# A change to a kernel

A Trainium2 kernel in Tile. Each change is traced through the code before it is run; then its result is given, and at the end why.

## The inputs

From the reference program:

~~~python
D_MODEL = 2048
BATCH = 1
SEQ = 512
DEPTH = 1
CTX_LEN = 256
GRID_W = 64
N_DIR = 2
MIX_WIDTH = D_MODEL
GLA_HEADS = 4
GLA_WIDTH = MIX_WIDTH // 2
GLA_DV = GLA_WIDTH // GLA_HEADS
GLA_DK = GLA_DV // 2
GLA_LR = 16
GLA_NORMALIZER = 16.0
MLSTM_HEADS = 4
MLSTM_WIDTH = MIX_WIDTH - GLA_WIDTH
MLSTM_DV = MLSTM_WIDTH // MLSTM_HEADS
MLSTM_DK = MLSTM_DV // 2
CHUNK = 64
D_FF = 128 * ((8 * D_MODEL // 3 + 127) // 128)
CONV_K = 3
EPS = 1e-6
PROJ_SIZES = (GLA_HEADS * GLA_DK, GLA_HEADS * GLA_DK, GLA_WIDTH, GLA_WIDTH, GLA_LR,
              MLSTM_HEADS * MLSTM_DK, MLSTM_HEADS * MLSTM_DK, MLSTM_WIDTH, MLSTM_WIDTH,
              N_DIR * 2 * MLSTM_HEADS)
PROJ_WIDTH = sum(PROJ_SIZES)
PROJ_SPLITS = tuple(int(s) for s in np.cumsum(PROJ_SIZES)[:-1])
kernel_name = 'hymba_gla_mlstm_convffn_prefix_block'
_drawn_inputs = setup_inputs
def setup_inputs(seed: int = 0) -> dict:
    key = jax.random.key(seed)
    ks = jax.random.split(key, 20)
    f32 = jnp.float32
    L = DEPTH
    def nrm(k, shape, s):
        return jax.random.normal(k, shape, f32) * s
    gate_base = jnp.array([0.0, 3.0], f32)[None, None, :, None]
    return {
        'x': nrm(ks[0], (BATCH, SEQ, D_MODEL), 1.0),
        'c': nrm(ks[1], (BATCH, D_MODEL), 1.0),
        'ctx': nrm(ks[2], (BATCH, CTX_LEN, D_MODEL), 1.0),
        'c_ctx': nrm(ks[3], (D_MODEL,), 1.0),
        'w_mod': nrm(ks[4], (L, D_MODEL, 6 * D_MODEL), D_MODEL ** -0.5),
        'b_mod': nrm(ks[5], (L, 6 * D_MODEL), 0.01),
        'g_norm1': 1.0 + nrm(ks[6], (L, D_MODEL), 0.05),
        'g_norm2': 1.0 + nrm(ks[7], (L, D_MODEL), 0.05),
        'w_in': nrm(ks[8], (L, D_MODEL, PROJ_WIDTH), D_MODEL ** -0.5),
        'gla_w_lr': nrm(ks[9], (L, N_DIR, GLA_LR, GLA_HEADS * GLA_DK), GLA_LR ** -0.5),
        'gla_b_lr': nrm(ks[10], (L, N_DIR, GLA_HEADS * GLA_DK), 0.1),
        'mlstm_b_gate': gate_base + nrm(ks[11], (L, N_DIR, 2, MLSTM_HEADS), 0.1),
        'gla_g_norm': 1.0 + nrm(ks[12], (L, GLA_DV), 0.05),
        'mlstm_g_norm': 1.0 + nrm(ks[13], (L, MLSTM_DV), 0.05),
        'w_out': nrm(ks[14], (L, MIX_WIDTH, D_MODEL), MIX_WIDTH ** -0.5),
        'w_up': nrm(ks[15], (L, D_MODEL, 2 * D_FF), D_MODEL ** -0.5),
        'conv_w': nrm(ks[16], (L, CONV_K, CONV_K, D_FF), 1.0 / CONV_K),
        'conv_b': nrm(ks[17], (L, D_FF), 0.01),
        'w_down': nrm(ks[18], (L, D_FF, D_MODEL), D_FF ** -0.5),
        'g_final': 1.0 + nrm(ks[19], (D_MODEL,), 0.05),
    }
def setup_inputs(seed=0):
    import zlib
    import numpy as np
    out = dict(_drawn_inputs(seed))
    spreads = {}
    factors = {'b_mod': 2.802,
     'gla_b_lr': 2.848,
     'gla_g_norm': 3.113,
     'mlstm_g_norm': 4.485,
     'conv_b': 21.515}
    for name, (base, spread) in spreads.items():
        noise = np.random.default_rng([zlib.crc32(name.encode()), seed]).standard_normal(out[name].shape)
        drawn = base * np.exp(spread * noise) if base else spread * noise
        out[name] = __import__('jax').numpy.asarray(drawn.astype(out[name].dtype))
    for name, factor in factors.items():
        out[name] = (out[name] * factor).astype(out[name].dtype)
    return out
~~~

## The kernel

This version passes the check below. Parts that the changes do not touch are left out, as marked.

~~~python
from contextlib import ExitStack
import numpy as np
import concourse.bacc as bacc
import concourse.bass as bass
import concourse.tile as tile
from concourse import mybir
from concourse._compat import with_exitstack
from concourse.bass_utils import run_bass_kernel_spmd
F32 = mybir.dt.float32
F32R = mybir.dt.float32r
U8 = mybir.dt.uint8
AF = mybir.ActivationFunctionType
ALU = mybir.AluOpType
PSUM = bass.MemoryType.PSUM
P = 128
HW = 256
D = 2048
KT = D // P
KP = KT // 2
T = 512
TJ = T // P
TC = 256
CJ = TC // P
H = 4
DK = 128
DV = 256
ROWS, GW = 8, 64
FF = 5504
NF = FF // P
EPS = 1e-6
SCALE = DK ** -0.5
DECAY = 1.0 / 16.0
LEVELS = [1, 2, 4, 8, 16, 32, 64]
QUADS = [3] + [4] * 10
NQ = len(QUADS)
GLA_COLS = {"q": 0, "k": 512, "v": 1024, "g": 2048, "lr": 3072}
ML_COLS = {"q": 3088, "k": 3600, "v": 4112, "g": 5136, "lr": 6160}
C_ID, C_LS, C_US, C_SEG = (P * i for i in range(4))
C_SA = C_SEG + T
C_ONE = C_SA + 96
C_LO = C_ONE + 1
C_END = C_LO + 64
def constants():
    c = np.zeros((P, C_END), np.float32)
    i = np.arange(P)
    c[:, C_ID : C_ID + P] = np.eye(P)
    c[:, C_LS : C_LS + P] = i[:, None] > i[None, :]
    c[:, C_US : C_US + P] = i[:, None] < i[None, :]
    c[:, C_SEG : C_SEG + T] = np.arange(T) % P > 0
    c[:, C_SA : C_SA + 96] = i[:, None] % 32 == np.arange(96)[None, :] % 32
    c[:, C_ONE] = 1.0
    c[64:96, C_LO] = -1.0
    c[32:64, C_LO + 1] = c[97, C_LO + 1] = -1.0
    return c
def picks():
    c = np.zeros((96, P), np.float32)
    for t in range(2):
        for d in range(2):
            for r in range(4):
                c[[16 + 8 * d + 4 * t + r, 80 + 8 * d + 4 * t + r], 36 * t + 32 * d + r] = 1.0
    c[0:36, 72:108] = np.eye(36)
    return c
def masks():
    m = np.zeros((P, len(LEVELS), P), np.float32)
    a, z = np.arange(P)[:, None], np.arange(P)[None, :]
    for n, b in enumerate(LEVELS):
        m[:, n, :] = (a // (2 * b) == z // (2 * b)) & (a // b != z // b)
    return m
@with_exitstack
def block_kernel(ctx: ExitStack, tc: tile.TileContext, a: dict, out: bass.AP):
    nc = tc.nc
    V, S, G, PE = nc.vector, nc.scalar, nc.gpsimd, nc.tensor
    def pool(stack, name, bufs=1, space=None, waits="pool"):
        if space is None:
            return stack.enter_context(tc.tile_pool(name=name, bufs=bufs, reuse_waits=waits))
        return stack.enter_context(tc.tile_pool(name=name, bufs=bufs, space=space, reuse_waits=waits))
    def sub(o, x, y):
        V.tensor_tensor(out=o, in0=x, in1=y, op=ALU.subtract)
    def mul(o, x, y):
        V.tensor_tensor(out=o, in0=x, in1=y, op=ALU.mult)
    def add(o, x, y):
        V.tensor_tensor(out=o, in0=x, in1=y, op=ALU.add)
    cast = [None]
    def split(hi, lo, x):
        cast[0] = S.copy(hi, x).ins
        return V.tensor_tensor(out=lo, in0=x, in1=hi.bitcast(F32), op=ALU.subtract).ins
    pinned = [False]
    def mm(*args, **kw):
        ins = PE.matmul(*args, **kw)
        if pinned[0]:
            tc.keep_in_program_order(ins)
    def tr(*args):
        ins = PE.transpose(*args)
        if pinned[0]:
            tc.keep_in_program_order(ins)
    def mm3(o, ah, al, bh, bl, start, stop, **kw):
        mm(o, ah, bh, start=start, stop=False, **kw)
        mm(o, ah, bl, start=False, stop=False, **kw)
        mm(o, al, bh, start=False, stop=stop, **kw)
    keep = pool(ctx, "keep")
    cst = keep.tile([P, C_END], F32, name="cst")
    cols = keep.tile([P, 148], F32, name="cols")
    msk = keep.tile([P, len(LEVELS), P], U8, name="msk")
    mtot = keep.tile([P, 128], F32, name="mtot")
    eps = keep.tile([P, 128], F32, name="eps")[:, 0:1]
    modc = {n: keep.tile([P, KT], F32, name=f"mod{n}") for n in (2, 3, 4, 5)}
# ... lines 107 to 120 left out
    banks8 = []
    def cc(off, n=P, p=P):
        return cst[0:p, off : off + n]
    ident = cc(C_ID)
# ... lines 125 to 127 left out
    def acc(name, shape=(P, T)):
        return (banks8[0] if banks8 else psA).tile(list(shape), F32, name=name, tag="acc")
    def psb(name, shape=(P, T)):
        return banks8[0].tile(list(shape), F32, name=name, tag="acc") if banks8 else \
            psB.tile(list(shape), F32, name=name, tag="psb")
    def ytile(k, name, shape=(P, T), dtype=F32):
        return yp.tile(list(shape), dtype, name=name, tag=f"y{k}")
    def acttile(k, part, name):
        return actp.tile([P, T], F32R, name=name, tag=f"a{part}{k}")
    def mean_rsqrt(s, n, v, t, o):
        S.activation(t, s, AF.Ln, scale=1.0 / n, bias=eps[0 : s.shape[0], :])
        V.tensor_scalar(out=v, in0=s, scalar1=1.0 / n, scalar2=EPS, op0=ALU.mult, op1=ALU.add)
        S.activation(o, t, AF.Exp, scale=-0.5)
        V.scalar_tensor_tensor(out=t, in0=o, scalar=-0.5, in1=o, op0=ALU.mult, op1=ALU.mult)
        mul(t, t, v)
        V.scalar_tensor_tensor(out=o, in0=t, scalar=1.5, in1=o, op0=ALU.add, op1=ALU.mult)
# ... lines 144 to 146 left out
    def fill():
        credit[0] += rate[0]
        while credit[0] >= 1:
            credit[0] -= 1
            if fillers:
                fillers.pop(0)()
    def load_raw(src, name, n=2, w=512):
        raw = wts[0].tile([P, n, w], F32, name=f"raw_{name}", tag="raw")
        nc.sync.dma_start(raw, src)
        return raw
    def split_new(x, name, shape, at=1):
        hi = wts[at].tile([P, *shape], F32R, name=f"hi_{name}", tag=f"hi{at}")
        lo = wts[at + 1].tile([P, *shape], F32R, name=f"lo_{name}", tag=f"lo{at}")
        parted[0] = split(hi, lo, x)
        return hi, lo
    def load_split(src, name, n=2, w=512):
        raw = load_raw(src, name, n, w)
        with tc.high_priority():
            parts = split_new(raw, name, (n, w))
        fill()
        return parts
    def behind(queue):
        stack = ExitStack()
        for ins in queue:
            stack.enter_context(tc.issue_after(ins))
        return stack
    def load_sums(src, name, queue=()):
        x = load_raw(src, name).rearrange("p a (b c) -> p (a b) c", c=HW)
        s = wts[5].tile([P, 4, HW], F32, name=f"sum_{name}", tag="sum")
        with tc.high_priority(), behind(queue):
            plain = split_new(x[:, 0:3, :], f"a{name}", (3, HW), 3)
            add(s[:, 0:2, :], x[:, 0:3:2, :], x[:, 3:4, :].to_broadcast([P, 2, HW]))
            add(s[:, 2, :], s[:, 1, :], x[:, 0, :])
            add(s[:, 3, :], s[:, 2, :], x[:, 1, :])
            sums = split_new(s, f"b{name}", (4, HW))
        return plain, sums
    def unit_steps(src, name, xh, xl, accs, late=False, rates=None):
# ... lines 184 to 200 left out
    def unit(src, name, xh, xl, n=4, late=False, rates=None):
        accs = [acc(f"{name}_{i}") for i in range(n)]
        for _ in unit_steps(src, name, xh, xl, accs, late, rates):
            pass
        return accs
    def weave(stages, steps):
        debt = 0.0
        for need in stages:
            debt += need
            while debt > 0:
                took = next(steps, None)
                if took is None:
                    debt = 0.0
                    break
                debt -= took
    def mod_load(region, n):
        raws = []
        for q in range(4):
            raws.append((wraw if q == 3 else mraw).tile([P, 4, 256], F32, name=f"raw_m{region}_{n}_{q}", tag="raw"))
            nc.sync.dma_start(raws[q], a["w_mod1"][8 * region + n, q])
        return raws
    def mod_rows(region, n, raws):
        bank = psb(f"ps_m{region}_{n}")
        ps = bank[:, 0:256]
        for q in range(4):
            for g in range(4):
                mm(ps[32 * g : 32 * g + 32, :], cact[:, 4 * q + g, :], raws[q][:, g, :],
                   start=(q == 0), stop=(q == 3), skip_group_check=True)
        rows = tmp.tile([P, 256], F32, name=f"rows_m{region}_{n}", tag="rows")
        with tc.high_priority():
            S.copy(rows, ps)
        return bank, rows
# ... lines 233 to 245 left out
    def mod_tile(name):
        if mod_raw:
            return mod_raw[-1].tile([P, 2, T], F32, name=name, tag="raw")
        mod_turn[0] ^= 1
        return wtile(name, ("sc", "qi")[mod_turn[0]], 2, T)
    def mod_chunk(region, k, i):
        name = f"m{region}_{k}_{i}"
        raw = mod_tile(f"raw_{name}")
        nc.sync.dma_start(raw, a["w_mod2"][i, region - 2, k])
        x = raw.rearrange("p a b -> p (a b)")
        at = 2 * (KT * (region - 2) + k) + i
        with tc.issue_after(parted[0]):
            V.scalar_tensor_tensor(out=x, in0=x, scalar=1.0, in1=crow[0], op0=ALU.mult, op1=ALU.mult,
                                   accum_out=mtot[:, at : at + 1])
    def mod_end(region):
        o = modc[region]
        m = mtot[:, 2 * KT * (region - 2) : 2 * KT * (region - 1)].rearrange("p (k i) -> p k i", i=2)
        add(o, m[:, :, 0], m[:, :, 1])
        add(o, o, bmod[:, 16 * region : 16 * region + 16])
        if region == 4:
            V.scalar_tensor_tensor(out=o, in0=o, scalar=1.0, in1=gn2, op0=ALU.add, op1=ALU.mult)
    def mod_row(i):
        crow[0] = accp.tile([P, KP * P], F32, name=f"crow{i}", tag="sums")
        nc.gpsimd.dma_start(crow[0], bass.AP(crow_d.tensor, crow_d.offset + KP * P * i, [[0, P], [1, KP * P]]))
    def mod_fillers(regions):
        fillers.append(lambda: mod_row(0))
        for i in range(2):
            for region in regions:
                fillers.extend(lambda r=region, k=k, i=i: mod_chunk(r, k, i) for k in range(KT))
                if i:
                    fillers.append(lambda r=region: mod_end(r))
            if i == 0:
                fillers.extend([lambda: mod_row(1)] + [lambda: None] * 4)
    def project_chunk(kp, wh, wl, o, g, first=0, last=KT - 1):
        ks = list(enumerate((2 * kp, 2 * kp + 1)))
        if g < 2:
# ... lines 282 to 294 left out
    BANKS = [(P, T)] * 2 + [(P, 2, DV)] * 2 + [(P, DK + DV)] * 2
    def project_steps(h, banks):
        for kp in range(KP):
            rate[0] = 1.25 if h > H else 0
            wh, wl = load_split(a["w_heads"][h, kp], f"h{h}_{kp}")
            for g in range(6):
                project_chunk(kp, wh, wl, banks[g], g)
                yield (1.36, 1.36, 1.44, 1.44, 1.04, 1.04)[g]
    def early_group(kp, g, w, sums):
        ps = psb(f"a1_{kp}_{g}", BANKS[g])
        project_chunk(kp, *w, ps, g, 2 * kp, 2 * kp + 1)
        o = old = sums[g]
        if g < 4 and kp in (0, EARLY):
            pl, tag = (actp, f"ah{KT - 4 + g}") if kp == 0 else (yp, f"y{4 + g}")
            o = sums[g] = pl.tile(list(BANKS[g]), F32, name=f"e{kp}_{g}", tag=tag)
# ... lines 310 to 315 left out
    def early_pair(w, sums):
        (wh, wl), ps = w, [psb(f"a1_0_{g}", BANKS[g]) for g in range(2)]
        for n, (ws, xs) in enumerate(((wh, hx[0]), (wl, hx[0]), (wh, hx[1]))):
            for k in range(2):
                for g in range(2):
                    mm(ps[g], ws[:, k, P * g : P * g + P], xs[k], start=(n == 0 and k == 0), stop=(n == 2 and k == 1))
        for g in range(2):
            sums[g] = actp.tile(list(BANKS[g]), F32, name=f"e0_{g}", tag=f"ah{KT - 4 + g}")
            with tc.high_priority():
                S.activation(sums[g], ps[g], AF.Copy, scale=SCALE if g == 0 else 1.0)
    early_both = []
    def project_first():
        banks = [acc(f"a0_{g}", BANKS[g]) for g in range(6)]
        both = accp.tile([P, CJ, T], F32, name="e0_c", tag="sums")
        early_both.append(both)
        sums = [None] * 4 + [both[:, j, 0 : DK + DV] for j in range(CJ)]
# ... lines 332 to 340 left out
        for _ in range(8):
# ... lines 342 to 395 left out
    glr = states.tile([98, T + TC], F32R, name="glr")
    acol = states.tile([P, 2, CJ + TJ, H], F32, name="acol")
    thr = states.tile([P, 2, TJ, H], F32, name="thr")
    gcol = states.tile([P, 2, TJ, H], F32, name="gcol")
    wc = states.tile([P, 2, CJ + 2 * TJ - 2, H], F32, name="wc")
    pick = states.tile([96, 128], F32R, name="pick")
    negg = [states.tile([36, T], F32R, name=f"neg{p}") for p in "hl"]
    bg = states.tile([36, 24], F32, name="bg")[:, 0:2]
    accp = pool(st_h, "accp")
    dram = ctx.enter_context(tc.tile_pool(name="dram", bufs=1, space=bass.MemoryType.DRAM))
    crow_d = dram.tile([KT, P], F32, name="crow_d", tag="crow")
# ... lines 407 to 410 left out
    EARLY = 4
# ... lines 412 to 415 left out
    wsm = xp.tile([P, KT, 32], F32, name="wsm")
    cact = xp.tile([P, KT, 32], F32, name="cact")
    cv = xp.tile([P, 32], F32, name="cv")
    ce = xp.tile([P, 32], F32, name="ce")
    bp1 = xp.tile([P, KT], F32, name="bp1")
    scol = xp.tile([P, KT, 2], F32, name="scol")
    shcol = xp.tile([P, KT, 2], F32, name="shcol")
    rstd = xp.tile([P, T + TC], F32, name="rstd")
# ... lines 424 to 427 left out
    xcp = [actp.tile([P, 2, TC], F32, name=f"xc{j}", tag=f"al{KT // 2 + j}") for j in range(KT // 2)]
# ... lines 429 to 439 left out
    def stream_rstd(xs, o, name, n):
        tot = xp.tile([P, T], F32, name=f"sq_{name}", tag="sqs")
        for k, x in enumerate(xs):
            sq = tot if k == 0 else tmp.tile([P, T], F32, name=f"sq_{name}{k}", tag="sq")
# ... lines 444 to 446 left out
        ps = psb(f"ss_{name}", (P, n))
        for i in range(0, T, n):
            mm(ps, ones, tot[:, i : i + n], start=(i == 0), stop=(i + n == T))
        var = tmp.tile([P, n], F32, name=f"var_{name}", tag="sq")
        scr = tmp.tile([P, n], F32, name=f"scr_{name}", tag="sq")
        mean_rsqrt(ps, D, var, scr, o)
    rl, rc = rstd[:, 0:T], rstd[:, T:]
    def modulate(n, streams):
# ... lines 455 to 459 left out
        for k in (2 * n, 2 * n + 1):
# ... lines 461 to 466 left out
            if "c" in streams:
                V.tensor_scalar(out=xc[k], in0=xc[k], scalar1=scol[:, k, 1:2],
                                scalar2=shcol[:, k, 1:2], op0=ALU.mult, op1=ALU.add)
                hc[0].append(hcp.tile([P, TC], F32R, name=f"hch{k}"))
                hc[1].append(hcp.tile([P, TC], F32R, name=f"hcl{k}"))
# ... lines 472 to 479 left out
    cr = [tmp.tile([KT, P], F32, name=f"cr{i}", tag="rows") for i in range(2)]
# ... lines 481 to 487 left out
    mskf = mraw.tile([P, len(LEVELS), P], F32, name="mskf", tag="raw")
# ... lines 489 to 491 left out
    pickf = mraw.tile([96, 128], F32, name="pickf", tag="raw")
# ... lines 493 to 495 left out
    def small_rows(i):
        c0, n = ((0, T), (T, TC))[i]
        ps = psb(f"glr{c0}", (96, n))
        mm(ps, cc(C_SA, 96), gm[i], start=True, stop=True)
        o = glr[0:96, c0 : c0 + n]
        with tc.high_priority():
            S.copy(o, ps)
            V.scalar_tensor_tensor(out=o, in0=o.bitcast(F32), scalar=cc(C_LO, 1, 96), in1=ps, op0=ALU.mult, op1=ALU.add)
    pinned[0] = True
    for c0, n, hs, m in ((0, T, hx, gm[0]), (T, TC, hc, gm[1])):
        ps = psb(f"gm{c0}", (P, n))
# ... lines 507 to 523 left out
    def wtile(name, tag, *shape):
        return (wkh if tag in ("qk", "v", "kn", "vn") else wk).tile([P, *shape], F32, name=name, tag=tag)
# ... lines 526 to 545 left out
    def log_sigmoid(o, ps, t):
        S.activation(t, ps, AF.Abs)
        S.activation(t, t, AF.Exp, scale=-1.0)
        S.activation(t, t, AF.Ln, bias=1.0)
        V.scalar_tensor_tensor(out=o, in0=ps, scalar=0.0, in1=t, op0=ALU.min, op1=ALU.subtract)
    def finish(h, ob, ssq, yT):
        var = wtile(f"var{h}", "st1", TJ)
        scr = wtile(f"scr{h}", "st2", TJ)
# ... lines 554 to 564 left out
    def gla_prep(h, out):
# ... lines 566 to 568 left out
        wlr = wk.tile([98, 2, DK], F32R, name=f"wlr{h}", tag="wlr")
# ... lines 570 to 598 left out
        ps = psb(f"cdec{h}", (P, CJ, 2, DK))
# ... lines 600 to 603 left out
        ps = psb(f"csum{h}", (P, 2, CJ, DK))
# ... lines 605 to 617 left out
    def crossed(ex, b, fwd):
        n = T // (2 * b)
        at, step = (b, T - b) if fwd else (0, T + b)
        return bass.AP(ex.tensor, ex.offset + at, [ex.ap[0], [2 * b, n], [step, 2], [1, b]])
    def level_decays(h, lv, bt):
        b = LEVELS[lv]
        n = T // (2 * b)
        ex = wk2.tile([P, 2, T], F32, name=f"ex{h}_{lv}", tag="ex")
# ... lines 626 to 634 left out
    def gla_ahead(h, prep):
        prep["ex"] = [level_decays(h, lv, prep["bt"]) for lv in range(2)]
    def gla(h, pair, qk, v, kn, vn, yT, prep, fill, after, pending, first=iter(())):
# ... lines 638 to 643 left out
        ps = psb(f"sd{h}", (P, TJ))
# ... lines 645 to 726 left out
    def ml_gates(end):
        W = T + TC
        rows = [slice(32 * d, 32 * d + H) for d in range(2)]
        lat0, ctx0 = (TC, 0), (0, T)
        li = wk2.tile([36, W], F32, name="li", tag="ex")
        pf = wk2.tile([36, W], F32, name="pf", tag="ex")
        ab = wk.tile([36, W], F32, name="ab", tag="tmp")
        cum = wk.tile([36, W], F32, name="cum", tag="la")
# ... lines 735 to 762 left out
        dg = wk.tile([36, TJ, H], F32, name="dg", tag="st1")
# ... lines 764 to 793 left out
    def mlstm(h, _, qk, v, kn, vn, yT):
# ... lines 795 to 804 left out
        for d in range(2):
# ... lines 806 to 810 left out
            ed = wk2.tile([P, 10 * P + 6], F32, name=f"ed{h}{d}", tag="ex")
# ... lines 812 to 819 left out
            G.affine_select(out=e, in_=e, compare_op=ALU.is_ge, fill=0.0, base=0,
                            pattern=[[0, TJ], [s, P]], channel_multiplier=-s)
            pd.append((e, ed[:, T:].rearrange("p (a b) -> p a b", b=DV + 2)))
        yield 4.2
        ps = psb(f"ktt{h}", (P, TJ, P))
        for i in range(TJ):
            tr(ps[:, i, :], k[:, P * i : P * i + P], ident)
        ktt = [ytile(14, f"ktt{h}0", (P, TJ - 1, P)), wtile(f"ktt{h}1", "cla", TJ - 1, P)]
        for d in range(2):
            V.tensor_tensor(out=ktt[d], in0=ps[:, d : d + 3, :],
                            in1=wc[:, d, CJ : CJ + 3, hh : hh + 1].to_broadcast([P, TJ - 1, P]), op=ALU.mult)
        yield 2.7
        c0 = wtile(f"c0{h}", "state", 2, DV + 2)
        st = [[c0[:, d, :]] + [pd[d][1][:, n, :] for n in range(TJ - 1)] for d in range(2)]
        for d in range(2):
            ps = psb(f"cst{h}{d}", (P, DV + 2))
            for j in range(CJ):
                mm(ps, kt[:, d, j, :], vn[j], start=(j == 0), stop=(j == CJ - 1))
            S.copy(c0[:, d, :], ps)
        yield 1.4
        ps = psb(f"s{h}", (P, TJ, P))
        for i in range(TJ):
            js = slice(P * i, P * i + P)
            mm(ps[:, i, :], k[:, js], q[:, js], start=True, stop=True)
        for d in range(2):
            mul(pd[d][0], pd[d][0], ps)
        yield 1.4
        for n in range(TJ - 1):
            for d, i in ((0, n), (1, 2 - n)):
                ps = psb(f"st{h}{d}{n}", (P, DV + 2))
                mm(ps, ktt[d][:, i, :], v[i + d], start=True, stop=True)
                V.scalar_tensor_tensor(out=st[d][n + 1], in0=st[d][n], scalar=wc[:, d, CJ + 3 + n, hh : hh + 1],
                                       in1=ps, op0=ALU.mult, op1=ALU.add)
# ... lines 853 to 856 left out
        for j in range(TJ):
            for d in range(2):
                po = psb(f"po{h}_{j}{d}", (P, DV + 2))
                js = slice(P * j, P * j + P)
                mm(po, qs[:, d, js], st[d][TJ - 1 - j if d else j], start=True, stop=False)
                mm(po, pd[d][0][:, j, :], v[j], start=False, stop=True)
                dn = wtile(f"dn{h}_{j}{d}", f"dn{d}", 1)
                V.tensor_scalar(out=dn, in0=po[:, DV : DV + 1], scalar1=-1.0, scalar2=thr[:, d, j, hh : hh + 1],
# ... lines 865 to 877 left out
    mod_fillers((2, 3, 4, 5))
    pinned[0] = True
    preps = [{} for _ in range(H)]
    def first_stages(tiles):
        prep = gla_prep(0, preps[0])
        next(prep)
        yield 1
        next(prep)
        yield 1.4
        small_rows(1)
        yield 1.4
        next(prep)
        yield 2.8
        gla_ahead(0, preps[0])
# ... lines 892 to 897 left out
        gla_ahead(2, preps[2])
        ends.append(end)
    ends = []
    def stages(h, tiles):
        yield 2.7
        if h >= H:
            yield from mlstm(h, *tiles, yT)
        elif h + 1 < H:
            end = yield from gla(h, *tiles, yT, preps[h], (4.1, 2), gla_prep(h + 1, preps[h + 1]), ends.pop())
            gla_ahead(h + 1, preps[h + 1])
            ends.append(end)
        else:
            end = yield from gla(h, *tiles, yT, preps[h], (2.7, 1.3), iter(()), ends.pop())
            yield from ml_gates(end)
    tiles = evict(0, first)
    for h in range(1, 2 * H):
        if h + 1 < 2 * H:
            accs = [acc(f"a{h + 1}_{g}", BANKS[g]) for g in range(6)]
            steps = project_steps(h + 1, accs)
        else:
            rate[0] = 1.5
            accs = [acc(f"ga0_{i}") for i in range(4)]
            steps = unit_steps(a["w_gates"][0], "ga0", *hx, accs)
        weave(first_stages(tiles) if h == 1 else stages(h, tiles), steps)
        for _ in steps:
# ... lines 923 to 930 left out
    rp = pool(st_3, "rp")
    mod_raw.append(pool(st_3, "mraw3", 4, waits="tile"))
    rate[0] = 1.75
    for g in range(4):
        if g:
            accs = unit(a["w_gates"][g], f"ga{g}", *hx)
        for i in range(4):
            k = 4 * g + i
            sg = gp.tile([P, T], F32, name=f"sg{k}", tag="sg")
            with tc.high_priority():
                S.activation(sg, accs[i], AF.Silu if g < 2 else AF.Sigmoid)
                mul(yT[k], yT[k], sg)
    tc.keep_in_program_order(S.preload_act_table_set("natural_log_exp_and_others"))
    yh, yl, x2 = [], [], []
    for k in range(KT):
        yh.append(acttile(k, "h", f"yTh{k}"))
        yl.append(acttile(k, "l", f"yTl{k}"))
        split(yh[k], yl[k], yT[k])
    def residual(k, ps, gate, sl=slice(0, T)):
        xx = x2[k][:, sl]
        V.scalar_tensor_tensor(out=xx, in0=ps, scalar=gate[:, k : k + 1], in1=xx, op0=ALU.mult, op1=ALU.add)
    def square(k, sums, pl, tag, sl=slice(0, T)):
        n = sl.stop - sl.start
        first = not sums
        sq = pl.tile([P, n], F32, name=f"sq{tag}{k}", tag=f"{tag}s" if first else f"{tag}{k}" if k >= KT - 2 else tag)
        S.activation(sq, x2[k][:, sl], AF.Square)
        if first or k >= KT - 2:
            sums.append(sq)
        else:
            add(sums[0], sums[0], sq)
    def idle_products(o, x, n):
        for _ in range(n):
            mm(o, ones, x, start=True, stop=True)
    def token_rstd(sums, pl, name, n=T, idle=0):
        nj = n // P
        ps = psb(f"ps_{name}", (P, nj))
        for i, sq in enumerate(sums):
            for j in range(nj):
                mm(ps[:, j : j + 1], sq[:, P * j : P * j + P], cst[:, C_ONE : C_ONE + 1],
                   start=(i == 0 and j == 0), stop=(i == len(sums) - 1), skip_group_check=True)
        var, scr, r = (pl.tile([P, nj], F32, name=f"{t}_{name}", tag=t) for t in ("rs1", "rs2", "rs3"))
        with tc.high_priority():
            mean_rsqrt(ps, D, var, scr, r)
        yield
        o = psb(f"rb_{name}", (P, n))
        idle_products(o[:, 0:P], sums[0][:, 0:P], idle)
        for j in range(nj):
            mm(o[:, P * j : P * j + P], r[:, j : j + 1].to_broadcast([P, P]), ident, start=True, stop=True)
        yield o
    x2d = [dram.tile([P, T], F32, name=f"x2d{k}", tag=f"x{k}") for k in range(KT)]
    sums2 = []
    for n in range(4):
        pinned[0] = n == 3
        accs = unit(a["w_out"][n], f"wo{n}", yh, yl)
        for k in range(4 * n, 4 * n + 4):
            x2.append(ytile(k, f"x2_{k}"))
            nc.sync.dma_start(x2[k], a["xT"][k])
        with tc.high_priority():
            for i in range(4):
                residual(4 * n + i, accs[i], modc[2])
                nc.gpsimd.dma_start(x2d[4 * n + i], x2[4 * n + i])
                square(4 * n + i, sums2, rp, "sq")
    with tc.high_priority():
        _, r2 = token_rstd(sums2, rp, "rms2", idle=4)
        idle_products(acc("idle", (P, P)), sums2[0][:, 0:P], 7)
    pinned[0] = False
    assert not fillers
# ... lines 998 to 1005 left out
    def operand(j, part, what, name, shape, dtype=F32R):
        return bp.tile(list(shape), dtype, name=name, tag=f"b{part}{what}{j}")
    def flat(x):
        return x.rearrange("p a b -> p (a b)")
    bq = [[operand(j, part, "q", f"bq{part}{j}", (P, 4, HW)) for j in range(KP)] for part in "hl"]
    bt = [[operand(j, part, "t", f"bt{part}{j}", (P, 3, HW)) for j in range(KP)] for part in "hl"]
    h2 = [[flat(b[k // 2][:, 2 * (k % 2) : 2 * (k % 2) + 2, :]) for k in range(KT)] for b in bq]
    with tc.high_priority():
        for k in range(KT):
            sk, bk = modc[4][:, k : k + 1], modc[3][:, k : k + 1]
            V.scalar_tensor_tensor(out=x2[k], in0=x2[k], scalar=sk, in1=r2, op0=ALU.mult, op1=ALU.mult)
            S.activation(h2[0][k], x2[k], AF.Identity, bias=bk)
            V.scalar_tensor_tensor(out=h2[1][k], in0=x2[k], scalar=bk, in1=h2[0][k].bitcast(F32), op0=ALU.add,
                                   op1=ALU.subtract)
    def half(k, i):
        return x2[k][:, HW * i : HW * i + HW]
    def rest(j):
        return half(4 * (j // 2) + 2, j % 2)
    def token_sums(j):
        k0, k1 = 2 * j, 2 * j + 1
        for k in (k0, k1):
            S.activation(x2[k], x2[k], AF.Identity, bias=modc[3][:, k : k + 1])
        sub(half(k0, 0), half(k0, 1), half(k0, 0))
        sub(half(k0, 1), half(k0, 1), half(k1, 1))
        sub(half(k1, 1), half(k1, 1), half(k0, 0))
        split(flat(bt[0][j][:, 0:2, :]), flat(bt[1][j][:, 0:2, :]), x2[k0])
        sub(rest(j), half(k1, 1), half(k1, 0))
        split(bt[0][j][:, 2, :], bt[1][j][:, 2, :], half(k1, 1))
    def token_last(j):
        split(bq[0][j][:, 1, :], bq[1][j][:, 1, :], rest(j))
    cwt = fp.tile([P, NF, 9], F32, name="cwt")
    cbt = fp.tile([P, 152], F32, name="cbt")[:, 0:NF]
    nc.sync.dma_start(cwt, a["conv_w"])
    nc.sync.dma_start(cbt, a["conv_b"])
    pads = fp.tile([P, 4, ROWS + 2, GW + 2], F32, name="pads")
    G.memset(pads, 0.0)
    gs = {}
    PRODUCTS = ((0, 0, bq, 0), (0, 1, bq, 2), (0, 2, bq, 1), (1, 2, bt, 2), (1, 0, bt, 1), (1, 1, bt, 0), (1, 3, bq, 3))
    def seven(src, name, queue=()):
        ps = [acc(f"{name}_{n}", (P, 2, HW)) for n in range(7)]
        for kp in range(KP):
            w = load_sums(src[kp], f"{name}_{kp}", queue if kp < 3 else ())
            for o, (g, s, b, c) in zip(ps, PRODUCTS):
                for m in range(2):
                    ms = slice(P * m, P * m + P)
                    mm3(o[:, m, :], w[g][0][:, s, ms], w[g][1][:, s, ms], b[0][kp][:, c, :], b[1][kp][:, c, :],
                        kp == 0 and m == 0, kp == KP - 1, skip_group_check=True)
        return ps
    def four(ps, name, put):
        p1, p2, p4, p6, p7, p5, p3 = ps
        u, v = ytile(9, f"u_{name}", (P, 2, HW)), ytile(11, f"v_{name}", (P, 2, HW))
        with tc.high_priority():
            S.copy(u, p1)
            put(0, 0, u, p2, ALU.add)
            sub(u, u, p6)
            sub(v, p7, u)
            put(1, 0, v, p4, ALU.subtract)
            put(1, 1, v, p5, ALU.add)
            sub(u, u, p5)
            put(0, 1, u, p3, ALU.add)
    def first_f(q):
        return 4 * q - 1 if q else 0
    def up_gate(q):
        if q == 0:
            accs = unit(a["w_up3"][0], "ug0", *h2, n=3, late=True)
            with tc.high_priority():
                for i, ps in enumerate(accs):
                    S.copy(pads[:, i, 1 : ROWS + 1, 1 : GW + 1], ps.rearrange("p (r c) -> p r c", c=GW))
        else:
            def put(mh, th, x, ps, op):
                V.tensor_tensor(out=pads[:, 2 * mh : 2 * mh + 2, 1 + 4 * th : 5 + 4 * th, 1 : GW + 1],
                                in0=x.rearrange("p m (r c) -> p m r c", c=GW),
                                in1=ps.rearrange("p m (r c) -> p m r c", c=GW), op=op)
            four(seven(a["w_up4"][2 * q - 2], f"ug{q}"), f"ug{q}", put)
    def convolve(q):
        convs = []
        for i in range(QUADS[q]):
# ... lines 1083 to 1092 left out
            S.activation(t, t, AF.Silu)
            convs.append(t)
        return convs
    def product(q, convs, i):
        if q == 0:
            gh, gl = (ytile((4, 5, 7, 15, 2, 6)[2 * i + n], f"g{p}{i}", dtype=F32R) for n, p in enumerate("hl"))
        elif q == NQ - 1:
            gh, gl = (operand(4 + i, p, "t", f"g{p}{first_f(q) + i}", (P, T)) for p in "hl")
        else:
            gh, gl = (ytile(2 * i + n, f"g{p}{first_f(q) + i}", dtype=F32R) for n, p in enumerate("hl"))
        split(gh, gl, convs[i])
        gs[first_f(q) + i] = (gh, gl)
    def up_val(q, convs, queue):
        def put(mh, th, x, ps, op):
            t = ytile(13, f"t{q}_{mh}{th}", (P, 2, HW))
            V.tensor_tensor(out=t, in0=x, in1=ps, op=op)
            for i in range(2):
                c = convs[2 * mh + i][:, HW * th : HW * th + HW]
                mul(c, c, t[:, i, :])
            if (mh, th) in ((1, 1), (0, 1)):
                for i in range(2):
                    product(q, convs, 2 * mh + i)
        four(seven(a["w_up4"][2 * q - 1], f"uv{q}", queue), f"uv{q}", put)
    def down_block(q, blk, by_f=False):
        accs = [acc(f"dn{q}_{blk}_{i}") for i in range(4)]
        fs = list(range(first_f(q), first_f(q) + QUADS[q]))
        for p in range(0, len(fs), 2):
            pair = fs[p : p + 2]
            wh, wl = load_split(a["w_down"][blk][:, pair[0] : pair[0] + len(pair), :], f"d{pair[0]}_{blk}", n=len(pair))
            order = [(i, ff) for i in range(4) for ff in range(len(pair))]
            if by_f:
                order = [(i, ff) for ff in range(len(pair)) for i in range(4)]
            for i, ff in order:
                f = pair[ff]
                mm3(accs[i], wh[:, ff, P * i : P * i + P], wl[:, ff, P * i : P * i + P],
                    gs[f][0], gs[f][1], f == fs[0], f == fs[-1])
        return accs
    def down_sums(q, blks, by_f=False):
        for blk in blks:
            accs = down_block(q, blk, by_f and blk == blks[0])
            with tc.high_priority():
                for i in range(4):
                    k = 4 * blk + i
                    name = f"st{q}_{k}"
                    t = ytile(15 if q else 0, name) if i == 3 else stp.tile([P, T], F32, name=name, tag="st")
                    S.activation(t, accs[i], AF.Copy, scale=modc[5][:, k : k + 1])
                    nc.gpsimd.dma_start(x2d[k], t, accum_op=ALU.add)
    up_gate(0)
    st_p.close()
    banks8.append(pool(ctx, "psM", 8, PSUM, waits="tile"))
    for j in reversed(range(KP)):
        token_sums(j)
    vals = []
    accs = [acc(f"uv0_{i}") for i in range(3)][::-1]
    for _ in unit_steps(a["w_up3"][1], "uv0", *h2, accs):
        pass
    for i, ps in enumerate(accs):
        vals.append(ytile((0, 1, 3)[i], f"uv0s{i}"))
        with tc.high_priority():
            S.copy(vals[i], ps)
    for j in range(KP):
# ... lines 1154 to 1162 left out
        up_val(q, convolve(q), queue)
    down_sums(NQ - 2, (3,))
    tc.keep_in_program_order(S.preload_act_table_set("natural_log_exp_and_others"))
    q = NQ - 1
    fs = list(range(first_f(q), NF))
    xf = [operand(j, "h", "q", f"xf{j}", (P, 2, T), F32) for j in range(KP)]
    x2 = [xf[k // 2][:, k % 2, :] for k in range(KT)]
    for k in range(12):
        nc.gpsimd.dma_start(x2[k], x2d[k])
    halves = [slice(0, T // 2), slice(T // 2, T)]
    class Late:
        at = {}
        def tile(self, shape, dtype, name, tag):
            n = self.at.setdefault(tag, len(self.at))
            return ytile((n + 8) % 16, name, shape, dtype)
    sqp = Late()
    sums3 = [[], []]
    for blk in range(3):
        accs = down_block(q, blk)
        with tc.high_priority():
            for i in range(4):
                residual(4 * blk + i, accs[i], modc[5])
        for k in range(4 * blk, 4 * blk + 4):
            for hf, sl in enumerate(halves):
                square(k, sums3[hf], sqp, f"fq{hf}", sl)
            S.activation(x2[k], x2[k], AF.Copy, scale=gnf[:, k : k + 1])
        if blk == 0:
            for k in range(12, KT):
                nc.gpsimd.dma_start(x2[k], x2d[k])
    wd = []
    for n, f in enumerate(fs):
        raw = wts[0].tile([P, T], F32, name=f"raw_dl{f}", tag="raw")
        wh, wl = (operand(n, part, "t", f"dl{part}{f}", (P, T)) for part in "hl")
        nc.sync.dma_start(raw, a["w_down"][3][:, f, :])
        with tc.high_priority():
            split(wh, wl, raw)
        wd.append((wh, wl))
    def scaled(hf, sl, r3):
        r3s = sqp.tile([P, T // 2], F32, name=f"r3s{hf}", tag=f"r3s{hf}")
        S.copy(r3s, r3)
        for k in range(0, KT, 2):
            o = operand(k // 2, "l", "q", f"o{hf}_{k}", (P, 2, T // 2), F32)
            for i in range(2):
                xx = x2[k + i][:, sl]
                if k + i >= 12:
                    V.scalar_tensor_tensor(out=o[:, i, :], in0=xx, scalar=gnf[:, k + i : k + i + 1], in1=r3,
                                           op0=ALU.mult, op1=ALU.mult)
                elif k in (2, 6) or k + i == 10:
                    G.tensor_tensor(out=o[:, i, :], in0=xx, in1=r3s, op=ALU.mult)
                else:
                    mul(o[:, i, :], xx, r3)
            eng = nc.scalar if hf and k % 4 == 2 else nc.sync
            eng.dma_start(out[k : k + 2, :, sl].rearrange("k p t -> p k t"), o)
    pinned[0] = True
    root = None
    for hf, sl in enumerate(halves):
        accs = [acc(f"dl{hf}_{i}", (P, T // 2)) for i in range(4)]
        order = [(n, i) for n in range(len(fs)) for i in range(4)]
        if hf == 1:
            order = [(n, i) for i in range(4) for n in range(len(fs))]
        for at, (n, i) in enumerate(order):
            if hf and at in (4, 8):
                with tc.high_priority():
                    r3 = next(root)
                    if at == 8:
                        scaled(0, halves[0], r3)
            gh, gl = gs[fs[n]]
            mm3(accs[i], wd[n][0][:, P * i : P * i + P], wd[n][1][:, P * i : P * i + P],
                gh[:, sl], gl[:, sl], n == 0, n == len(fs) - 1)
        with tc.high_priority():
            for i in range(4):
                residual(12 + i, accs[i], modc[5], sl)
                square(12 + i, sums3[hf], sqp, f"fq{hf}", sl)
        root = token_rstd(sums3[hf], sqp, f"rmsf{hf}", T // 2, idle=4 * hf)
    with tc.high_priority():
        _, r3 = root
        scaled(1, halves[1], r3)
    pinned[0] = False
def arrange(x, c, ctx, c_ctx, w_mod, b_mod, g_norm1, g_norm2, w_in, gla_w_lr, gla_b_lr, mlstm_b_gate,
            gla_g_norm, mlstm_g_norm, w_out, w_up, conv_w, conv_b, w_down, g_final):
    def col(v):
        return v.reshape(-1, P).T
    def blocks(w, n):
        return w.reshape(-1, 2, P, n).transpose(0, 2, 1, 3)
    w_in, w_out, w_up, w_down = w_in[0], w_out[0], w_up[0], w_down[0]
    r = {}
    r["consts"] = constants()
    r["masks"] = masks()
    r["picks"] = picks()
    r["cols"] = np.concatenate([col(g_norm1[0]), col(g_norm2[0]), col(b_mod[0]), col(g_final), col(gla_g_norm[0]),
                                col(mlstm_g_norm[0])], 1)
    r["c_row"] = c[0].reshape(KT, P)
    r["cvec"] = np.concatenate([col(c[0]), col(c_ctx)], 1)
    r["xT"] = x[0].T.reshape(KT, P, T)
    r["ctxT"] = ctx[0].T.reshape(KT // 2, 2, P, TC).transpose(0, 2, 1, 3)
    r["w_mod1"] = w_mod[0][:, : 2 * D].reshape(4, 4, P, 16, 256).transpose(3, 0, 2, 1, 4)
    r["w_mod2"] = w_mod[0][:, 2 * D :].T.reshape(4, KT, P, 2, 2, T).transpose(3, 0, 1, 2, 4, 5)
    small = np.concatenate([w_in[:, GLA_COLS["lr"] : GLA_COLS["lr"] + 16], w_in[:, ML_COLS["lr"] : ML_COLS["lr"] + 16]], 1)
    r["w_small"] = small.reshape(KT, P, 32).transpose(1, 0, 2)
    heads = []
    for cols in (GLA_COLS, ML_COLS):
        for h in range(H):
            w = np.concatenate([w_in[:, cols[n] + s * h : cols[n] + s * h + s]
                                for n, s in (("q", DK), ("k", DK), ("v", DV))], 1)
            heads.append(blocks(w, 512))
    r["w_heads"] = np.stack(heads)
    gates = np.concatenate([w_in[:, cols["g"] : cols["g"] + 1024] for cols in (GLA_COLS, ML_COLS)], 1)
    r["w_gates"] = np.stack([blocks(gates[:, 512 * g : 512 * g + 512], 512) for g in range(4)])
    lr = np.zeros((2, 98, H * DK), np.float32)
    for row in range(0, 96, 32):
        lr[:, row : row + 16] = gla_w_lr[0]
    lr[:, 96:] = gla_b_lr[0][:, None, :]
    r["w_lr"] = lr.reshape(2, 98, H, DK).transpose(2, 1, 0, 3)
    bg = np.zeros((36, 2), np.float32)
    for d in range(2):
        bg[32 * d : 32 * d + H] = mlstm_b_gate[0, d].T
    r["b_gate"] = bg
    r["w_out"] = np.stack([blocks(w_out[:, 512 * n : 512 * n + 512], 512) for n in range(4)])
    up = np.stack([blocks(w_up[:, FF * s + 384 + 512 * q : FF * s + 896 + 512 * q], 512)
                   for q in range(10) for s in range(2)])
    r["w_up4"] = up.reshape(20, KP, P, 4, HW)[:, :, :, [0, 2, 3, 1], :].reshape(up.shape)
    r["w_up3"] = np.stack([blocks(w_up[:, FF * s : FF * s + 384], 384) for s in range(2)])
    r["w_down"] = w_down.reshape(NF, P, 4, 512).transpose(2, 1, 0, 3)
    r["conv_w"] = conv_w[0].reshape(9, NF, P).transpose(2, 1, 0)
    r["conv_b"] = col(conv_b[0])
    return {k: np.ascontiguousarray(v) for k, v in r.items()}
def build(nc, arrays):
    ins = {k: nc.dram_tensor(f"in_{k}", v.shape, mybir.dt.from_np(v.dtype), kind="ExternalInput").ap()
           for k, v in arrays.items()}
    out = nc.dram_tensor("out_0", (KT, P, T), F32, kind="ExternalOutput").ap()
    with tile.TileContext(nc) as tc:
        block_kernel(tc, ins, out)
def kernel(**inputs):
    arrays = arrange(**{k: np.asarray(v) for k, v in inputs.items()})
    nc = bacc.Bacc("TRN2", target_bir_lowering=False, num_devices=1, dynamic_dma_scratch_size=1024)
    build(nc, arrays)
    r = run_bass_kernel_spmd(nc, [{f"in_{k}": v for k, v in arrays.items()}], core_ids=[0])
    return r.results[0]["out_0"].reshape(D, T).T.reshape(1, T, D)
~~~

## The check

Each version is built for the chip and then run in the instruction-level simulator with its race detector on. The run must end, and the outputs must be finite and agree with the reference within bounds. A version can fail by a data race, a semaphore race, a deadlock, NaN or inf, wrong values, a read of memory that it has not written, or a refusal by the build. The simulator fills memory that was never written with NaN and refuses most reads of bytes that still belong to an earlier tile. Tile gives a tile its slot at its first write; tiles of one tag take their slots in the order in which the code first writes them, while other ready work may be reordered; a deadlock over slots is found when the kernel is built.

## Change 1, to the kernel above

~~~diff
--- before.py
+++ after.py
@@ -961,21 +961,22 @@
     def idle_products(o, x, n):
         for _ in range(n):
             mm(o, ones, x, start=True, stop=True)
-    def token_rstd(sums, pl, name, n=T, idle=0):
-        nj = n // P
-        ps = psb(f"ps_{name}", (P, nj))
+    def token_rstd(sums, pl, name, sl=slice(0, T), idle=0):
+        n = sl.stop - sl.start
+        cuts = [(c, min(P, n - c)) for c in range(0, n, P)]
+        ps = psb(f"ps_{name}", (P, len(cuts)))
         for i, sq in enumerate(sums):
-            for j in range(nj):
-                mm(ps[:, j : j + 1], sq[:, P * j : P * j + P], cst[:, C_ONE : C_ONE + 1],
+            for j, (c, w) in enumerate(cuts):
+                mm(ps[0:w, j : j + 1], sq[:, c : c + w], cst[:, C_ONE : C_ONE + 1],
                    start=(i == 0 and j == 0), stop=(i == len(sums) - 1), skip_group_check=True)
-        var, scr, r = (pl.tile([P, nj], F32, name=f"{t}_{name}", tag=t) for t in ("rs1", "rs2", "rs3"))
+        var, scr, r = (pl.tile([P, len(cuts)], F32, name=f"{t}_{name}", tag=t) for t in ("rs1", "rs2", "rs3"))
         with tc.high_priority():
             mean_rsqrt(ps, D, var, scr, r)
         yield
         o = psb(f"rb_{name}", (P, n))
         idle_products(o[:, 0:P], sums[0][:, 0:P], idle)
-        for j in range(nj):
-            mm(o[:, P * j : P * j + P], r[:, j : j + 1].to_broadcast([P, P]), ident, start=True, stop=True)
+        for j, (c, w) in enumerate(cuts):
+            mm(o[:, c : c + w], r[0:w, j : j + 1].to_broadcast([w, P]), cc(C_ID, w, w), start=True, stop=True)
         yield o
     x2d = [dram.tile([P, T], F32, name=f"x2d{k}", tag=f"x{k}") for k in range(KT)]
     sums2 = []
@@ -1169,7 +1170,7 @@
     x2 = [xf[k // 2][:, k % 2, :] for k in range(KT)]
     for k in range(12):
         nc.gpsimd.dma_start(x2[k], x2d[k])
-    halves = [slice(0, T // 2), slice(T // 2, T)]
+    parts = [slice(0, 320), slice(320, T)]
     class Late:
         at = {}
         def tile(self, shape, dtype, name, tag):
@@ -1177,37 +1178,43 @@
             return ytile((n + 8) % 16, name, shape, dtype)
     sqp = Late()
     sums3 = [[], []]
-    for blk in range(3):
+    def squares(k):
+        for hf, sl in enumerate(parts):
+            square(k, sums3[hf], sqp, f"fq{hf}", sl)
+    for blk in range(2):
         accs = down_block(q, blk)
         with tc.high_priority():
             for i in range(4):
                 residual(4 * blk + i, accs[i], modc[5])
         for k in range(4 * blk, 4 * blk + 4):
-            for hf, sl in enumerate(halves):
-                square(k, sums3[hf], sqp, f"fq{hf}", sl)
+            squares(k)
             S.activation(x2[k], x2[k], AF.Copy, scale=gnf[:, k : k + 1])
         if blk == 0:
             for k in range(12, KT):
                 nc.gpsimd.dma_start(x2[k], x2d[k])
-    wd = []
+    wd = [[], []]
+    for n in range(0, len(fs), 2):
+        wh, wl = load_split(a["w_down"][2][:, fs[n] : fs[n] + 2, :], f"d{fs[n]}_2")
+        wd[0].extend((wh[:, i], wl[:, i]) for i in range(2))
     for n, f in enumerate(fs):
         raw = wts[0].tile([P, T], F32, name=f"raw_dl{f}", tag="raw")
         wh, wl = (operand(n, part, "t", f"dl{part}{f}", (P, T)) for part in "hl")
         nc.sync.dma_start(raw, a["w_down"][3][:, f, :])
         with tc.high_priority():
             split(wh, wl, raw)
-        wd.append((wh, wl))
+        wd[1].append((wh, wl))
     def scaled(hf, sl, r3):
-        r3s = sqp.tile([P, T // 2], F32, name=f"r3s{hf}", tag=f"r3s{hf}")
+        n = sl.stop - sl.start
+        r3s = sqp.tile([P, n], F32, name=f"r3s{hf}", tag=f"r3s{hf}")
         S.copy(r3s, r3)
         for k in range(0, KT, 2):
-            o = operand(k // 2, "l", "q", f"o{hf}_{k}", (P, 2, T // 2), F32)
+            o = operand(k // 2, "l", "q", f"o{hf}_{k}", (P, 2, n), F32)
             for i in range(2):
                 xx = x2[k + i][:, sl]
-                if k + i >= 12:
+                if k + i >= 8:
                     V.scalar_tensor_tensor(out=o[:, i, :], in0=xx, scalar=gnf[:, k + i : k + i + 1], in1=r3,
                                            op0=ALU.mult, op1=ALU.mult)
-                elif k in (2, 6) or k + i == 10:
+                elif k in (2, 6):
                     G.tensor_tensor(out=o[:, i, :], in0=xx, in1=r3s, op=ALU.mult)
                 else:
                     mul(o[:, i, :], xx, r3)
@@ -1215,28 +1222,30 @@
             eng.dma_start(out[k : k + 2, :, sl].rearrange("k p t -> p k t"), o)
     pinned[0] = True
     root = None
-    for hf, sl in enumerate(halves):
-        accs = [acc(f"dl{hf}_{i}", (P, T // 2)) for i in range(4)]
-        order = [(n, i) for n in range(len(fs)) for i in range(4)]
-        if hf == 1:
-            order = [(n, i) for i in range(4) for n in range(len(fs))]
-        for at, (n, i) in enumerate(order):
-            if hf and at in (4, 8):
-                with tc.high_priority():
-                    r3 = next(root)
-                    if at == 8:
-                        scaled(0, halves[0], r3)
-            gh, gl = gs[fs[n]]
-            mm3(accs[i], wd[n][0][:, P * i : P * i + P], wd[n][1][:, P * i : P * i + P],
-                gh[:, sl], gl[:, sl], n == 0, n == len(fs) - 1)
-        with tc.high_priority():
-            for i in range(4):
-                residual(12 + i, accs[i], modc[5], sl)
-                square(12 + i, sums3[hf], sqp, f"fq{hf}", sl)
-        root = token_rstd(sums3[hf], sqp, f"rmsf{hf}", T // 2, idle=4 * hf)
+    for hf, sl in enumerate(parts):
+        for b, blk in enumerate((2, 3)):
+            accs = [acc(f"dl{hf}{blk}_{i}", (P, sl.stop - sl.start)) for i in range(4)]
+            order = [(n, i) for n in range(len(fs)) for i in range(4)]
+            if hf and b:
+                order = [(n, i) for i in range(4) for n in range(len(fs))]
+            for at, (n, i) in enumerate(order):
+                if hf and b == 0 and at in (5, 14):
+                    with tc.high_priority():
+                        r3 = next(root)
+                        if at == 14:
+                            scaled(0, parts[0], r3)
+                gh, gl = gs[fs[n]]
+                wh, wl = wd[b][n]
+                mm3(accs[i], wh[:, P * i : P * i + P], wl[:, P * i : P * i + P],
+                    gh[:, sl], gl[:, sl], n == 0, n == len(fs) - 1)
+            with tc.high_priority():
+                for i in range(4):
+                    residual(4 * blk + i, accs[i], modc[5], sl)
+                    square(4 * blk + i, sums3[hf], sqp, f"fq{hf}", sl)
+        root = token_rstd(sums3[hf], sqp, f"rmsf{hf}", sl, idle=4 * hf)
     with tc.high_priority():
         _, r3 = root
-        scaled(1, halves[1], r3)
+        scaled(1, parts[1], r3)
     pinned[0] = False
 def arrange(x, c, ctx, c_ctx, w_mod, b_mod, g_norm1, g_norm2, w_in, gla_w_lr, gla_b_lr, mlstm_b_gate,
             gla_g_norm, mlstm_g_norm, w_out, w_up, conv_w, conv_b, w_down, g_final):
~~~

### Trace

1. Hunks in order.
 - `token_rstd`: takes a slice `sl` and builds `cuts`. `ps` becomes `(P, len(cuts))`; its products write `ps[0:w, j : j + 1]`. `var`, `scr` and `r` get `len(cuts)` columns. The broadcast products use `r[0:w, ...]` and `cc(C_ID, w, w)`.
 - `halves` becomes `parts` = 0:320 and 320:512.
 - `squares(k)` is factored out, and the early loop covers blocks 0 and 1 only.
 - `wd` becomes two lists. Block 2 comes through `load_split` (tags raw, hi1, lo1); block 3 uses operand tags bht0..3 and blt0..3 as before.
 - `scaled`: sizes follow `n`; gnf is applied for `k + i >= 8`; the GpSimd cases are reduced to k = 2 and 6.
 - Tail loop: two parts by two blocks, accumulators `(P, 320)` or `(P, 192)`, `next(root)` at 5 and 14 in block 2 of part 1.

2. `token_rstd` for rms2: the default slice gives n = 512 and cuts (0,128), (128,128), (256,128), (384,128). Each w is 128, so `ps` is (P, 4) with all rows written. `cc(C_ID, 128, 128)` equals `ident`. The call passes `idle=4` by keyword. This use is unchanged.

3. `token_rstd` for part 0: n = 320, so the cuts are (0,128), (128,128), (256,64). `ps` is `(P, 3)`. The square tiles are `(P, 320)`, so `sq[:, 256:320]` is in bounds. sums3[0] holds three tiles: the running one, k = 14 and k = 15.
 - Trip i=0, j=0: writes `ps[0:128, 0:1]` with start true.
 - Trip i=0, j=2: writes `ps[0:64, 2:3]`, M = 64.
 - Trip i=2, j=2: adds into `ps[0:64, 2:3]`, stop true.
 Does the single start flag serve column 2? Per the Trainium skill's PSUM page, a first matmul clears the has_written bits of the whole 2 KiB bank over the quadrants it writes. The 128-row first product covers all four, so column 2 overwrites and then adds. The accumulation into rows 0..63 is right.

4. Who writes rows 64..127 of column 2? The only writers of `ps` are those products, and for j = 2 all three stop at row 64. There is no memset, and no idle product into `ps` (idle products go to `o`). The next line is `mean_rsqrt(ps, D, var, scr, r)`, with the whole tile passed. Inside it:
 - `S.activation(t, s, AF.Ln, scale=1.0 / n, bias=eps[0 : s.shape[0], :])` reads `s` = ps[0:128, 0:3]; `s.shape[0]` is 128, so eps is taken on all rows too.
 - `V.tensor_scalar(out=v, in0=s, ...)` reads the same 128 by 3 region.
 Both therefore read ps[64:128, 2], 64 words that nobody writes under this tile's name.

5. What lies in those bytes? After `banks8` is filled, `psb` and `acc` both take tag acc from eight banks. Part 0 first-writes dl02_0..3 and dl03_0..3, eight tiles. Part 1 then takes four banks for dl12_0..3 at positions 0..3. Position 5 runs `next(root)`, so `ps_rmsf0` follows and takes a bank freed by an older tile of the tag. By rotation that is one of dl03, whose 320 columns on all 128 partitions include word 2 of rows 64..127. Whichever bank it is, it has been used before, and the bytes at rows 64..127 still belong to the older tile. The has_written bits do not help, since clearing them writes no data. The stated simulator rule refuses most reads of bytes that still belong to an earlier tile.

6. Could the bad rows be harmless because they are unused later? The broadcast reads `r[0:w, j : j + 1]`, which for j = 2 is rows 0..63, so the junk never reaches `o` by value. The read in step 4 happens anyway, before any use is decided. The later restriction closes the value question, not the read. Part 1 repeats it: n = 192 gives cuts (0,128), (128,64), and rows 64..127 of column 1 are read unwritten.

7. Broadcast products: for w = 64 the stationary operand is [64, 128], the moving operand is the identity's leading 64 by 64 block, and the output is `o[:, 256:320]`. Contraction over 64 partitions, both starting at 0, with 128 output rows: legal, and it yields r[t] on every partition. Idle products for part 1 write 128 of 192 columns, then are overwritten by start=True products.

8. Shapes and tags. An accumulator of 320 fp32 is 1280 bytes, under one 2 KiB bank. `o` in `scaled` is (P, 2, 320) = 2560 bytes against 4096 for tag blq. y tiles are 2048 bytes and square tiles need 1280. Late numbering: fq0s..fq1 take y8..y11, fq014 and fq015 take y12 and y13, rs1..rs3 take y14, y15 and y0, r3s0 takes y1. The y0..y7 products of quad 9 were last read by `down_sums(NQ - 2, (3,))`; the last quad's products sit in t4..t7. No clash.

9. `wd[0]`: fs is 39..42, so two `load_split` calls each leave a (P, 2, 512) pair alive into part 1. This needs two slots of hi1 and lo1. The pool definitions are left out, so no finding is drawn. `wh[:, i]` gives (P, 512), sliced 128 at a time. `fill()` has no filler left.

10. gnf: k = 0..7 are prescaled in the loop; 8..15 are scaled in `scaled` through the `>= 8` test. x2[8..11] come from `range(12)`, x2[12..15] from the block 0 load. Residuals of each part touch only its own slice, and `scaled(0, ...)` follows part 0's residuals for both blocks. The values agree.

11. PSUM order in part 1: dl12 x4, ps, rb, dl13 x4 make ten over eight banks. The last ones wait for part 0 residuals, for `mean_rsqrt`, or for readers of rb, none of which needs a later PE product. No cycle is seen. GpSimd reads `r3s` in SBUF, not PSUM.

12. Weighing: the read of ps[64:128, 2] follows on every schedule, as no line writes those words. It comes before any numerical effect, and had it been let through, Ln of a leftover negative value could give NaN in unused rows. The slot count of hi1/lo1 is the lesser uncertainty, and would show at the build. The forecast is a refused read of PSUM bytes still holding another tile's data.

Verdict before the run: it reads memory that it has not written, or goes out of bounds (chance of passing: 6 in 100).

### Result

The version read memory that it had not written, or went out of bounds.

~~~text
RuntimeError: Attempt to read data for psum tensor ps_rmsf0_23252 (id: 666) accessed memory that's potentially conflicting with
  - dl03_0_23167 (line 129, id: 658)
~~~

## Trying a fix

Steps 4 and 5 found this: `ps_rmsf0_23252` (id 666) is `ps`, and `dl03_0_23167` (id 658) still owns rows 64..127 of column 2. A repair must fill every row that `mean_rsqrt` reads; moving the short cut back to a full 128 tokens does, in part 1 too.

~~~diff
--- before.py
+++ after.py
@@ -964,5 +964,5 @@
     def token_rstd(sums, pl, name, sl=slice(0, T), idle=0):
         n = sl.stop - sl.start
-        cuts = [(c, min(P, n - c)) for c in range(0, n, P)]
+        cuts = [(min(c, n - P), P) for c in range(0, n, P)]
         ps = psb(f"ps_{name}", (P, len(cuts)))
         for i, sq in enumerate(sums):
~~~

The cuts become 0, 128, 192 for 320 tokens and 0, 64 for 192, all 128 wide, so every word of `ps` is written. In `o` the 64 shared columns are written twice by start=True products with the same values, in queue order. Tile counts and sizes stay. The rms2 call is unchanged. The remaining risk is a fault later in the tail that the refused read hid, such as the reuse of a slot in part 1. Chance of passing: 85 in 100.

The patched version passed the check.

The run confirms that with all 128 rows of `ps` written the refusal is gone and the values agree; the patched version was not run on a chip. This cures the fault: the whole-tile read now takes only written words. Given up is the short last cut, so 64 tokens are summed and broadcast twice per part. The width `w` is now always 128, and a slice under 128 tokens would need another form; no caller has one. Filling the rows is not the only repair: reading the last column on its written rows alone would obey the rule as well.

## Why change 1 failed

The deciding rule is the checker's: it refuses most reads of bytes that still belong to an earlier tile, those of `mean_rsqrt` among them. Before the change both callers passed lengths that are multiples of 128, so each product filled its column on every partition.

By the code only the checker objects: the broadcast reads `r[0:w, ...]`, so values computed from the stale rows never reach an output (not run on a chip).

The trace in hindsight. The forecast was right. Step 4 decided it, by setting the row limit of the products beside the whole-tile read, and step 5 placed the tile on a bank of the `dl03` tiles, which the message narrows to that of `dl03_0`. Step 6 rightly separated the harmless value from the refused read. Step 11 leaves out a wait: if the banks rotate as step 5 assumes, the last two of the ten, `dl13_2` and `dl13_3`, take the banks of `dl12_0` and `dl12_1` and wait for part 1's own block 2 residuals, while `dl13_0` and `dl13_1` wait for part 0's. None of these needs a later product, so its conclusion stands. Step 9 left the slots of hi1 and lo1 open because their pools are left out; the failing version reached the simulator and the patched version, which keeps those loads, passed, so that doubt and the absence of a slot cycle in step 11 are settled for the build and simulator. The failing version stopped before part 1's matching read, in step 6, so that read was not run.

To carry over. When a change lets a write fill only part of a tile, as a short last piece does, compare the rows and columns written with those that each read takes, even if later uses are narrowed.
